# A change to a kernel

A Trainium2 kernel in raw Bass. Each change is traced through the code before it is run; then its result is given, and at the end why.

## The inputs

From the reference program:

~~~python
D_MODEL = 2048
BATCH = 1
SEQ = 256
DEPTH = 2
N_MIXERS = 2
N_DN_LAYERS = (DEPTH + 1) // 2
N_S5_LAYERS = DEPTH // 2
DN_K_HEADS = 16
DN_V_HEADS = 32
DN_HEAD_DIM = 128
DN_KEY_DIM = DN_K_HEADS * DN_HEAD_DIM
DN_VAL_DIM = DN_V_HEADS * DN_HEAD_DIM
DN_CONV_DIM = 2 * DN_KEY_DIM + DN_VAL_DIM
DN_CONV_K = 5
DN_CHUNK = 64
DN_IN_DIM = DN_CONV_DIM + DN_VAL_DIM + 4 * DN_V_HEADS
S5_GROUP = 16
S5_GROUPS = D_MODEL // S5_GROUP
S5_STATE = 64
S5_DT_MIN = 1e-3
S5_DT_MAX = 1e-1
FFN_HIDDEN = -(-8 * D_MODEL // (3 * 256)) * 256
RMS_EPS = 1e-6
kernel_name = "hybrid_deltanet_s5_encoder"
_drawn_inputs = setup_inputs
def setup_inputs(seed: int = 0) -> dict:
    key = jax.random.key(seed)
    ks = iter(jax.random.split(key, 40))
    nrm = lambda shape, s: jax.random.normal(next(ks), shape, jnp.float32) * s
    gain = lambda shape: 1.0 + nrm(shape, 0.05)
    D, F = D_MODEL, FFN_HIDDEN
    G, P, Q = S5_GROUPS, S5_STATE, S5_GROUP
    nd, ns = N_DN_LAYERS, N_S5_LAYERS
    return {
        "x": nrm((BATCH, SEQ, D), 1.0),
        "c": nrm((BATCH, D), 1.0),
        "mod_w": nrm((DEPTH, D, 6 * D), D ** -0.5),
        "mod_b": nrm((DEPTH, 6 * D), 0.01),
        "norm_pre_mix": gain((DEPTH, D)),
        "norm_post_mix": gain((DEPTH, D)),
        "norm_pre_ffn": gain((DEPTH, D)),
        "norm_post_ffn": gain((DEPTH, D)),
        "dn_w_in": nrm((nd, D, DN_IN_DIM), D ** -0.5),
        "dn_conv_w": nrm((nd, DN_CONV_K, DN_CONV_DIM), DN_CONV_K ** -0.5),
        "dn_a_log": jnp.log(jax.random.uniform(next(ks), (nd, 2, DN_V_HEADS), jnp.float32, 1.0, 16.0)),
        "dn_dt_bias": 1.0 + nrm((nd, 2, DN_V_HEADS), 0.1),
        "dn_norm_w": gain((nd, DN_HEAD_DIM)),
        "dn_w_out": nrm((nd, DN_VAL_DIM, D), DN_VAL_DIM ** -0.5),
        "s5_w_in": nrm((ns, D, D), D ** -0.5),
        "s5_lam_re": -0.5 * jnp.exp(nrm((ns, 2, G, P), 0.05)),
        "s5_lam_im": math.pi * jnp.arange(P, dtype=jnp.float32) + nrm((ns, 2, G, P), 0.05),
        "s5_log_step": jax.random.uniform(next(ks), (ns, 2, G), jnp.float32,
                                          math.log(S5_DT_MIN), math.log(S5_DT_MAX)),
        "s5_b_re": nrm((ns, 2, G, P, Q), (2 * Q) ** -0.5),
        "s5_b_im": nrm((ns, 2, G, P, Q), (2 * Q) ** -0.5),
        "s5_c_re": nrm((ns, 2, G, Q, P), (2 * P) ** -0.5),
        "s5_c_im": nrm((ns, 2, G, Q, P), (2 * P) ** -0.5),
        "s5_d": nrm((ns, D), 1.0),
        "s5_w_glu": nrm((ns, D, D), D ** -0.5),
        "s5_w_out": nrm((ns, D, D), D ** -0.5),
        "ffn_w_gate": nrm((DEPTH, D, F), D ** -0.5),
        "ffn_w_up": nrm((DEPTH, D, F), D ** -0.5),
        "ffn_w_down": nrm((DEPTH, F, D), F ** -0.5),
    }
def setup_inputs(seed=0):
    import zlib
    import numpy as np
    out = dict(_drawn_inputs(seed))
    spreads = {}
    factors = {'dn_dt_bias': 62.168,
     's5_lam_re': 200.0,
     'dn_a_log': 8.0,
     's5_lam_im': 28.664,
     's5_log_step': 38.072,
     's5_b_re': 38.264,
     's5_b_im': 38.4,
     's5_c_re': 38.632,
     's5_c_im': 38.16}
    for name, (base, spread) in spreads.items():
        noise = np.random.default_rng([zlib.crc32(name.encode()), seed]).standard_normal(out[name].shape)
        drawn = base * np.exp(spread * noise) if base else spread * noise
        out[name] = __import__('jax').numpy.asarray(drawn.astype(out[name].dtype))
    for name, factor in factors.items():
        out[name] = (out[name] * factor).astype(out[name].dtype)
    return out
~~~

## The kernel

This version passes the check below. Parts that the changes do not touch are left out, as marked.

~~~python
import math
from contextlib import ExitStack
import concourse.bass as bass
from concourse import mybir
ALU = mybir.AluOpType
ACT = mybir.ActivationFunctionType
F32 = mybir.dt.float32
F32R = mybir.dt.float32r
I32 = mybir.dt.int32
AX_X = mybir.AxisListType.X
ds = bass.ds
P = 128
# ... lines 13 to 19 left out
HEAD_LINKS = 44
S5_LINKS = 18
S5OUT = (14, 8, 19, 21)
class Chain:
# ... lines 24 to 29 left out
    def enter(self, i, per):
        self.off, self.start = i * per, self.n
    def leave(self, per, trips):
        assert self.n - self.start == per, (self.n - self.start, per)
        self.n, self.off = self.start + per * trips, 0
def trunk(nc, a, out):
# ... lines 36 to 39 left out
    VH = a["dn_a_log"].shape[2]
    KH = VH // 2
    DV = VH * P
    QOFF, KOFF, VOFF, ZOFF, ABOFF = 0, KH * P, 2 * KH * P, 2 * KH * P + DV, 2 * KH * P + 2 * DV
# ... lines 44 to 52 left out
    with ctx:
# ... lines 54 to 60 left out
        whi = sb("whi", 2 * TILE, F32R).rearrange("p (s n) -> p s n", s=2)
# ... lines 62 to 76 left out
        tbl = sb("tbl", 4 * 128).rearrange("p (k h u) -> p k h u", k=4, h=KH)
# ... lines 78 to 160 left out
        hi_ready = sem("hi_ready")
# ... lines 162 to 270 left out
        n_dout = n_head + PER_HEAD * KH
# ... lines 272 to 279 left out
        m_dout = m_head + 6 * KH
# ... lines 281 to 285 left out
        m_gu1 = m_sout + KT
        m_dn1 = m_gu1 + 2 * FT
        post_m = [m_gu0, m_sin, m_gu1, m_dn1 + FT]
        def slot_of(n0, j, ring):
            return (n0 + j) % ring
        def load(sp, n0, i, per, j, src, cols=TILE, view=None):
            s = slot_of(n0, j, RAW)
            if n0 + j >= RAW:
                sp.wait_ge(raw_used, i * per + (n0 + j - RAW + 1))
            dst = raw[:, s, :] if view is None else view(raw[:, s, :])
            sp.dma_start(dst, src).then_inc(raw_landed[s], 16)
        def cols_view(kts):
            return lambda v: v.rearrange("p (k n) -> p k n", k=kts)
        def load_cols(sp, n0, i, per, j, w, k0, kts, c0, width):
            load(sp, n0, i, per, j,
                 w[k0 * P:(k0 + kts) * P, ds(c0, width)].rearrange("(k p) n -> p k n", p=P), view=cols_view(kts))
        def load_rows(sp, n0, i, per, j, w, r0):
            load(sp, n0, i, per, j, w[ds(r0, P), :])
        def load_mod(sp, n0, i, per, j, layer, k, chunk):
            load(sp, n0, i, per, j, MODK[layer, ds(k * P, P), chunk * D:(chunk + 1) * D])
        def landed(eng, n0, i, per, j):
            s = slot_of(n0, j, RAW)
            eng.wait_ge(raw_landed[s], i * (per // RAW * 16) + 16 * ((n0 + j) // RAW + 1))
        def split_hi(act, n0, npr, j, m0, mpr, jm, i):
            landed(act, n0, i, npr, j)
            if m0 + jm >= 2 or not isinstance(i, int):
                act.wait_ge(w_used, i * mpr + (m0 + jm - 1))
            act.activation(whi[:, (m0 + jm) % 2, :], raw[:, slot_of(n0, j, RAW), :],
                           ACT.Identity).then_inc(hi_ready, 1)
        def split_lo(dve, n0, npr, j, m0, mpr, jm, i):
            dve.wait_ge(hi_ready, i * mpr + (m0 + jm + 1))
            dve.tensor_tensor(wlo[:, (m0 + jm) % 2, :], raw[:, slot_of(n0, j, RAW), :],
                              whi[:, (m0 + jm) % 2, :].bitcast(F32), ALU.subtract).then_inc(raw_used, 1)
        def mod_acc(dve, n0, i, per, j, acc, k):
            landed(dve, n0, i, per, j)
            if n0 + j > 0:
                dve.wait_ge(raw_used, i * per + (n0 + j))
            s = slot_of(n0, j, RAW)
            dve.scalar_tensor_tensor(out=acc, in0=raw[:, s, :], scalar=cond[:, ds(k, 1)], in1=acc,
                                     op0=ALU.mult, op1=ALU.add).then_inc(raw_used, 1)
        def split_ready(pe, n0, npr, j, m0, mpr, jm, i):
            pe.wait_ge(raw_used, i * npr + (n0 + j + 1))
        def three(pe, o, lh, ll, rh, rl, start, stop):
            pe.matmul(o, lh, rh, start=start, stop=False, skip_group_check=True)
            pe.matmul(o, lh, rl, start=False, stop=False, skip_group_check=True)
            return pe.matmul(o, ll, rh, start=False, stop=stop, skip_group_check=True)
        def fm_block(pe, o, s, c0, stride, kts, k0, first, last):
            for k in range(kts):
                c = k * stride + c0
                mm = three(pe, o, whi[:, s, c:c + P], wlo[:, s, c:c + P], hhi[:, k0 + k, :], hlo[:, k0 + k, :],
                           first and k == 0, last and k == kts - 1)
            return mm
        def tm_pass(pe, s, st, first, last):
            for c in range(NT):
                h, l = shi[:, st, c * P:(c + 1) * P], slo[:, st, c * P:(c + 1) * P]
                for n in range(4):
                    pe.matmul(ps[:, 4 * c + n, :], h, whi[:, s, n * 512:(n + 1) * 512], start=first, stop=False,
                              skip_group_check=True)
                for n in range(4):
                    pe.matmul(ps[:, 4 * c + n, :], h, wlo[:, s, n * 512:(n + 1) * 512], start=False, stop=False,
                              skip_group_check=True)
                for n in range(4):
                    mm = pe.matmul(ps[:, 4 * c + n, :], l, whi[:, s, n * 512:(n + 1) * 512], start=False, stop=last,
                                   skip_group_check=True)
            return mm
        def stage_hi(act, src, m0, mpr, jm, i):
            if m0 + jm >= 2 or not isinstance(i, int):
                act.wait_ge(w_used, i * mpr + (m0 + jm - 1))
            act.activation(shi[:, (m0 + jm) % 2, :], src, ACT.Identity)
        def stage_lo(dve, src, m0, mpr, jm, i):
            dve.wait_ge(hi_ready, i * mpr + (m0 + jm + 1))
            dve.tensor_tensor(slo[:, (m0 + jm) % 2, :], src, shi[:, (m0 + jm) % 2, :].bitcast(F32), ALU.subtract)
        def newton(ch, dve, y, x, t):
            ch.link(dve.tensor_scalar(y.bitcast(I32), x.bitcast(I32), -0.5, RSQRT_SEED, ALU.mult, ALU.add))
            for _ in range(3):
                ch.link(dve.tensor_tensor(t, y, y, ALU.mult))
                ch.link(dve.scalar_tensor_tensor(out=t, in0=t, scalar=-0.5, in1=x, op0=ALU.mult, op1=ALU.mult))
                ch.link(dve.scalar_tensor_tensor(out=y, in0=t, scalar=1.5, in1=y, op0=ALU.add, op1=ALU.mult))
        def bc(v, n):
            return v.unsqueeze(2).to_broadcast([P, v.shape[1], n])
        def rep(v, n):
            return v.unsqueeze(1).to_broadcast([P, n, v.shape[1]])
        def norm_col(which, layer):
            at = (which * 2 + layer) * KT
            return normc[:, at:at + KT]
        SUB = [dict(layer=s // 2, pre=0 if s % 2 == 0 else 2, post=1 if s % 2 == 0 else 3,
                    sh=0 if s % 2 == 0 else 3, sc=1 if s % 2 == 0 else 4, gt=2 if s % 2 == 0 else 5)
               for s in range(4)]
        gwrow_of = [gwrow_mix, gwrow_ffn, gwrow_mix, gwrow_ffn]
        def mod_cols(layer, chunk):
            return modc[:, layer, chunk * KT:(chunk + 1) * KT]
        FINALS = [(0, [0, 1], macc), (0, [2, 3], macc), (0, [4, 5], macc), (1, [0, 1, 2, 3], macc4),
# ... lines 378 to 382 left out
        def _(sp):
# ... lines 384 to 405 left out
            with sp.Fori(0, KT - 1) as k:
# ... lines 407 to 419 left out
            with sp.Fori(0, KH) as h:
# ... lines 421 to 431 left out
            def gateup(n0, layer, loops):
# ... lines 433 to 437 left out
                if lm:
                    with sp.Fori(0, lm) as i:
# ... lines 440 to 444 left out
                with sp.Fori(0, lp) as i:
                    for r in range(2):
                        pair(n1, i, 8, 4 * r, i * 512 + (r * 256 + lm * 512))
            def down(n0, w, kts, lm, layer):
                if lm:
                    with sp.Fori(0, lm) as i:
# ... lines 451 to 456 left out
                if kts // 4 > lm:
                    with sp.Fori(0, kts // 4 - lm) as i:
# ... lines 459 to 467 left out
            def square(n0, w):
                with sp.Fori(0, 4) as i:
# ... lines 470 to 500 left out
        def plan(n0, m0, kts, lm):
            out_, i, its = [], 0, kts // 4
            while i < its:
                per = 8 if i < lm else 4
                end = i + 1 if i in (0, its - 1) else (min(lm, its - 1) if i < lm else its - 1)
                out_.append((n0, m0 + 4 * i, 4 * i, end - i, per, i == 0, end == its))
# ... lines 507 to 511 left out
        def run(eng, trips, body):
            if trips == 1:
                body(0)
            else:
                with eng.Fori(0, trips) as i:
                    body(i)
        @block.tensor
        def _(pe):
# ... lines 520 to 540 left out
            def token_major(n0, m0, kts, lm):
                for nb, mb, _, trips, per, first, last in plan(n0, m0, kts, lm):
# ... lines 543 to 548 left out
            def half_tile(h, k, prev):
                j, half = k // 2, k % 2
                s = (m_head + j) % 2
                if half == 0:
                    split_ready(pe, n_head, PER_HEAD, j, m_head, 6, j, h)
                if j < 2:
                    if k == 0 and prev:
                        pe.wait_ge(cbuf_ready, h * 2 - 1)
                    mm = fm_block(pe, ps[:, QK_BANK, j * T:(j + 1) * T], s, half * 8 * P, P, 8, 8 * half,
                                  half == 0, half == 1)
                elif j < 4:
                    if k == 4 and prev:
                        pe.wait_ge(cbuf_ready, h * 2)
                    mm = fm_block(pe, ps[:, V_BANK, half * T:(half + 1) * T], s, half * P, 2 * P, 8, 8 * (j - 2),
                                  j == 2 and half == 0, j == 3)
                else:
                    if k == 8 and prev:
                        pe.wait_ge(zg_ready, h)
                    for kt in range(8):
                        kk = 8 * (j - 4) + kt
                        mm = three(pe, ps[:, Z_BANK, half * T:(half + 1) * T],
                                   hhi[:, kk, half * P:(half + 1) * P], hlo[:, kk, half * P:(half + 1) * P],
                                   whi[:, s, kt * 2 * P:(kt + 1) * 2 * P], wlo[:, s, kt * 2 * P:(kt + 1) * 2 * P],
                                   j == 4 and half == 0 and kt == 0, j == 5 and kt == 7)
# ... lines 573 to 600 stand in the diff
                    for u in range(4):
                        mm = pe.transpose(ps[:, TT[d], u * P:(u + 1) * P], Sm[:, 4 * d + u, :], ident)
                    mm.then_inc(t0_ps, 1)
                for l in range(LV):
                    for d in range(2):
                        if l == 0:
                            pe.wait_ge(t0_ready, h * 2 + (d + 1))
                        else:
                            pe.wait_ge(t_ready, at_level(h, l - 1, d))
                        for u in range(4):
                            mm = pe.matmul(ps[:, XY[d], u * 64:(u + 1) * 64], Bm[:, 4 * d + u, :],
                                           changed(Tm[:, 4 * d + u:4 * d + u + 1, :], l, d)[:, 0],
                                           start=True, stop=True)
                        mm.then_inc(x_ps, 1)
                    for d in range(2):
                        pe.wait_ge(xm_ready, at_level(h, l, d))
                        if l > 0:
                            pe.wait_ge(s_ready, at_level(h, l - 1, d))
                        for u in range(4):
                            mm = pe.matmul(ps[:, XY[d], 256 + u * 64:256 + (u + 1) * 64], Sm[:, 4 * d + u, :],
                                           Xm[:, d, u, :], start=True, stop=True)
                        mm.then_inc(y_ps, 1)
                    for d in range(2):
                        pe.wait_ge(t_ready, at_level(h, l, d))
# ... lines 625 to 631 stand in the diff
                        mm = pe.matmul(ps[:, XY[d], v * P:(v + 1) * P], Sm[:, 4 * d + 2 * v + d, :],
                                       Vb[:, 4 * d + 2 * v + d, :], start=True, stop=True)
                    mm.then_inc(u0_ps, 1)
                pe.wait_ge(ktail_ready, h + 1)
                for d in range(2):
                    pe.wait_ge(u0_ready, h * 2 + (d + 1))
                    for v in range(2):
                        mm = pe.matmul(ps[:, TT[d], v * P:(v + 1) * P], Kt[:, d, v, :],
                                       Vn[:, 4 * d + 2 * v + d, :], start=True, stop=True)
                    mm.then_inc(st_ps, 1)
                for d in range(2):
                    pe.wait_ge(st_ready, h * 2 + (d + 1))
                    state = Ssb[:, d, :, :].rearrange("p v i -> p (v i)")
                    pe.matmul(ps[:, XY[d], 256:512], qkT[:, 3 - d, :], state, start=True, stop=True)\
                        .then_inc(ks_ps, 1)
                    pe.matmul(ps[:, TT[d], 256:512], qkT[:, 1 - d, :], state, start=True, stop=True)\
                        .then_inc(ks_ps, 1)
                for d in range(2):
                    pe.wait_ge(r1_ready, h * 2 + (d + 1))
                    for v in range(2):
                        mm = pe.matmul(ps[:, XY[d], v * P:(v + 1) * P], Sm[:, 4 * d + 2 * v + 1 - d, :],
                                       R1[:, d, v, :], start=True, stop=True)
                    mm.then_inc(v1_ps, 1)
                pe.wait_ge(aqk_ready, h * 2 + 2)
                pe.wait_ge(v1_ready, h * 2 + 2)
                for u in range(4):
                    for d in range(2):
# ... lines 659 to 664 stand in the diff
                mm.then_inc(oT_ps, 1)
            def pair_gemm(nb, nper, jn, mb, mper, jm, i, bank):
                for j in range(2):
                    split_ready(pe, nb, nper, jn + j, mb, mper, jm + j, i)
                    for b in range(2):
                        mm = fm_block(pe, ps[:, bank, b * T:(b + 1) * T], (mb + jm + j) % 2, b * P, 2 * P, 8, 8 * j,
                                      j == 0 and b == 0, j == 1)
                    mm.then_inc(w_used, 1)
            def gateup(n0, m0, q0, lm, lp):
                def pairs(i, nb, nper, mb, q):
                    for r in range(2):
                        jn = (nper // 2) * r
                        pe.wait_ge(gate_used, i * 2 + (q + r + 1))
                        pair_gemm(nb, nper, jn, mb, 8, 4 * r, i, r)
                        pe.wait_ge(hid_ready, i * 2 + (q + r + 1))
                        pair_gemm(nb, nper, jn + 2, mb, 8, 4 * r + 2, i, 2 + r)
                if lm:
                    with pe.Fori(0, lm) as i:
                        pairs(i, n0, 16, m0, q0)
                with pe.Fori(0, lp) as i:
                    pairs(i, n0 + 16 * lm, 8, m0 + 8 * lm, q0 + 2 * lm)
            def square(n0, m0, q0):
                with pe.Fori(0, 4) as i:
                    for r in range(2):
                        pe.wait_ge(fm_done, i * 2 + (q0 + r + 1))
                        pair_gemm(n0, 4, 2 * r, m0, 4, 2 * r, i, r)
# ... lines 691 to 710 left out
            with pe.Fori(0, KH - 1) as h:
                core(h, lambda k: half_tile(h + 1, k, True))
            core(KH - 1, lambda k: None)
            pe.wait_ge(oT_ready, KH)
# ... lines 715 to 784 left out
            with pe.Fori(0, NJ) as j:
# ... lines 786 to 801 left out
        def _(pool):
            ch = Chain(pool, pools)
            def select(view, pattern, base, cm, op=ALU.is_ge, fill=0.0):
                ch.link(pool.affine_select(out=view, in_=view, compare_op=op, fill=fill, base=base,
                                           pattern=pattern, channel_multiplier=cm))
            pool.memset(small, 0.0).then_inc(consts_ready, 1)
            ch.link(pool.memset(ones, 1.0))
            ch.link(pool.memset(ident, 0.0))
# ... lines 810 to 812 left out
            ch.link(pool.memset(mkq[:, :, 0, :], 1.0))
            ch.link(pool.memset(mkq[:, :, 1, :], DK_SCALE))
# ... lines 815 to 818 left out
            ch.link(pool.memset(m1, 0.0))
# ... lines 820 to 822 left out
            ch.link(pool.memset(mlv, -1.0))
# ... lines 824 to 837 left out
            def core(h, later):
                if later:
                    pool.wait_ge(oss_ready, h)
                    pool.wait_ge(og_ready, h)
                    pool.wait_ge(oT_ps, h)
                for d in range(2):
                    for dst, src in ((grow, g_rows), (brow, b_rows)):
                        pool.dma_start(dst[:, 4 * d:4 * d + 4, :].rearrange("p (v c) i -> p v (c i)", v=2),
                                       src[ds(h * 2 + d * VH, 2), :].partition_broadcast(P)).then_inc(rows_landed, 16)
                if later:
                    pool.wait_ge(tt_ps, h * (2 * LV))
                for d in range(2):
                    pool.wait_ge(e_ready, h * 2 + (d + 1))
                    pool.wait_ge(rows_landed, h * 64 + 64)
                    pool.tensor_tensor(Bm[:, 4 * d:4 * d + 4, :], eD[:, d * 512:(d + 1) * 512].rearrange("p (u i) -> p u i", u=4),
                                       brow[:, 4 * d:4 * d + 4, :], ALU.mult).then_inc(eb_ready, 1)
                for d in range(2):
                    pool.wait_ge(km_ready, h + 1)
                    for v in range(2):
                        mm = pool.tensor_tensor(Aqk[:, 4 * d + 2 * v:4 * d + 2 * v + 2, :], km[:, d, 1, :, :],
                                                eD[:, d * 512 + v * 256:d * 512 + (v + 1) * 256].rearrange("p (u i) -> p u i", u=2),
                                                ALU.mult)
                    mm.then_inc(aqk_ready, 1)
            core(0, False)
            with pool.Fori(0, KH - 1) as h:
                core(h + 1, True)
# ... lines 864 to 871 left out
            ch.link(pool.memset(gmask, 0.0))
            for sgn in range(2):
                for e in range(2):
                    v = gmask[64 * e:64 * e + 64, sgn, :].rearrange("p (g e c) -> p g e c", g=4, e=2)[:, :, e, :]
                    ch.link(pool.memset(v, 1.0 if sgn == 0 else -1.0))
            ch.link(pool.iota(iota, pattern=[[1, T]], base=0, channel_multiplier=0,
                              allow_small_or_imprecise_dtypes=True))
            pool.sem_inc(s5_act, 1)
            with pool.Fori(0, NJ) as j:
# ... lines 881 to 904 left out
        def _(act):
            ch = Chain(act, acts)
# ... lines 907 to 927 left out
            def stream(n0, m0, kts, lm, src):
                for nb, mb, kb_, trips, per, first, last in plan(n0, m0, kts, lm):
# ... lines 930 to 939 left out
            def gateup(n0, m0, q0, lm, lp):
                def pairs(i, nb, nper, mb, q):
                    for r in range(2):
                        jn = (nper // 2) * r
                        for j in range(4):
                            split_hi(act, nb, nper, jn + j, mb, 8, 4 * r + j, i)
                            if j == 3:
                                gate_tanh_of(i * 2 + (q + r), r, i * 8 + (mb + 4 * r + 2))
                if lm:
                    with act.Fori(0, lm) as i:
                        pairs(i, n0, 16, m0, q0)
                with act.Fori(0, lp) as i:
                    pairs(i, n0 + 16 * lm, 8, m0 + 8 * lm, q0 + 2 * lm)
            def head_hi(h, j):
                split_hi(act, n_head, PER_HEAD, j, m_head, 6, j, h)
            def core(h, nxt):
                act.wait_ge(w_used, h * 6 + (m_head + 2))
                act.wait_ge(o_ps, h)
                for edge in (slice(0, PAD), slice(PAD + T, 2 * PAD + T)):
                    act.activation(cbuf[:, :, edge], ones[:, 0:4 * PAD].rearrange("p (t n) -> p t n", t=4), IDT,
                                   scale=0.0)
                act.activation(cbuf[:, 0:2, PAD:PAD + T], ps[:, QK_BANK, :].rearrange("p (t n) -> p t n", t=2),
                               IDT).then_inc(cbuf_ready, 1)
# ... lines 963 to 981 stand in the diff
                    act.wait_ge(de_ready, h + 1)
                    act.activation(eD[:, d * 512:(d + 1) * 512], eD[:, d * 512:(d + 1) * 512], ACT.Exp).then_inc(e_ready, 1)
                act.wait_ge(e_ready, h * 2 + 2)
                for d in range(2):
                    for v in range(2):
# ... lines 987 to 993 stand in the diff
                                   IDT).then_inc(t0_ready, 1)
                for l in range(LV):
                    for d in range(2):
                        act.wait_ge(tt_ps, at_level(h, l, d))
# ... lines 998 to 1006 stand in the diff
                                   ps[:, XY[d], 0:256].rearrange("p (v i) -> p v i", v=2), IDT).then_inc(u0_ready, 1)
                for d in range(2):
                    act.wait_ge(ks_ps, h * 4 + (2 * d + 2))
                    for v in range(2):
                        u = 4 * d + 2 * v + 1 - d
                        m = act.activation(QSs[:, 2 * v + 1 - d, :], ps[:, TT[d], 256 + v * P:256 + (v + 1) * P], IDT,
                                           scale=cols[:, 3, u:u + 1])
                    m.then_inc(qs_ready, 1)
                for d in range(2):
                    act.wait_ge(v1_ps, h * 2 + (d + 1))
                    act.activation(Vn[:, 4 * d:4 * d + 4, :].rearrange("p (v c) i -> p v c i", v=2)[:, :, 1 - d, :],
                                   ps[:, XY[d], 0:256].rearrange("p (v i) -> p v i", v=2), IDT).then_inc(v1_ready, 1)
                act.wait_ge(o_ready, h + 1)
                act.wait_ge(ss_ready, h + 1)
                for u in range(4):
                    m = act.activation(junk[:, u * P:(u + 1) * P], Osb[:, u, :], ACT.Square, accum_out=small[:, 48 + u:49 + u])
                m.then_inc(oss_ready, 1)
                act.wait_ge(oT_ps, h + 1)
                act.activation(oT[:, ds(h * 2, 2), :], ps[:, TT[0], :].rearrange("p (v t) -> p v t", v=2), IDT,
                               scale=misc[:, 32:33]).then_inc(oT_ready, 1)
            act.sem_inc(fm_done, 2)
            act.wait_ge(params_ready, 1)
            ch.link(act.activation(cond, misc[:, 0:KT], ACT.Tanh, scale=0.5))
            act.wait_ge(mod_ready, 1)
            pre_norm(0)
            split_hi(act, n_ab, 1, 0, m_ab, 1, 0, 0)
            act.wait_ge(ab_dve, 1)
            act.activation(abw[:, 2, :], abw[:, 1, :], ACT.Tanh, scale=0.5)
            ch.link(act.activation(abw[:, 3, :], abw[:, 0, :], ACT.Abs))
            act.activation(small[:, 2:3], small[:, 0:1], ACT.Exp)
            act.activation(abw[:, 3, :], abw[:, 3, :], ACT.Exp, scale=-1.0).then_inc(ab_act, 1)
            act.wait_ge(ab_dve, 2)
            act.activation(abw[:, 5, :], abw[:, 4, :], ACT.Ln).then_inc(ab_act, 1)
            act.wait_ge(tbl_ready, 1)
# ... lines 1041 to 1049 stand in the diff
            pre_norm(1)
            gateup(n_gu0, m_gu0, 0, LOOPM, 3)
            act.wait_ge(hid_ready, 2 + FT // 2)
            stream(n_dn0, m_dn0, FT, LOOPM, hid)
            post(1)
            pre_norm(2)
            def square(n0, m0, q0, evacuate):
                with act.Fori(0, 4) as i:
                    for r in range(2):
                        for j in range(2):
                            split_hi(act, n0, 4, 2 * r + j, m0, 4, 2 * r + j, i)
                        act.wait_ge(w_used, i * 4 + (m0 + 2 * r + 2))
                        evacuate(i, r)
            act.wait_ge(x_stored, 32)
            square(n_sin, m_sin, 0, lambda i, r: act.activation(
                uT[:, ds(i * 4 + 2 * r, 2), :], ps[:, r, :].rearrange("p (b t) -> p b t", b=2), IDT).then_inc(fm_done, 1))
            act.wait_ge(s5_dve_a, 1)
            act.activation(s5w[:, 5, :], s5w[:, 3, :], ACT.Tanh, scale=0.5).then_inc(s5_act_a, 1)
            act.wait_ge(s5_dve_a, 2)
            act.activation(s5w[:, 9, :], s5w[:, 8, :], ACT.Sin, scale=TWO_PI)
            act.activation(s5w[:, 10, :], s5w[:, 8, :], ACT.Sin, scale=TWO_PI / 2).then_inc(s5_act_a, 1)
            with act.Fori(0, NJ) as j:
# ... lines 1072 to 1108 left out
        def _(dve):
            ch = Chain(dve, dves)
            link = ch.link
# ... lines 1112 to 1127 left out
            def post(s, eps):
# ... lines 1129 to 1131 left out
                newton(ch, dve, small[:, 18:20], small[:, 16:18], small[:, 20:22])
# ... lines 1133 to 1141 left out
            def pre_norm(s):
# ... lines 1143 to 1147 left out
                newton(ch, dve, small[:, 28:30], small[:, 26:28], small[:, 30:32])
# ... lines 1149 to 1156 left out
            def stream(n0, m0, kts, lm, src, acc, mods):
                for nb, mb, kb_, trips, per, first, last in plan(n0, m0, kts, lm):
# ... lines 1159 to 1172 left out
                dve.wait_ge(gate_used, q + 3)
                dve.wait_ge(w_used, m_done)
                tt(hid[:, ds(jq * 2, 2), :], ftt[:, r, :].rearrange("p (b t) -> p b t", b=2),
                   ps[:, 2 + r, :].rearrange("p (b t) -> p b t", b=2), ALU.mult).then_inc(hid_ready, 1)
            def gateup(n0, m0, q0, lm, lp):
                def tiles(i, nb, nper, mb, r):
                    jn = (nper // 2) * r
                    for j in range(4):
                        split_lo(dve, nb, nper, jn + j, mb, 8, 4 * r + j, i)
                    if nper == 16:
                        for c in range(4):
                            mod_acc(dve, nb, i, 16, jn + 4 + c, macc4[:, c, :], i * 2 + r)
                def pairs(i, nb, nper, mb, q):
                    for r in range(2):
                        tiles(i, nb, nper, mb, r)
                        gate_up_out(i * 2 + (q + r), r, i * 2 + (q - q0 + r), i * 8 + (mb + 4 * r + 4))
                if lm:
                    with dve.Fori(0, lm) as i:
                        pairs(i, n0, 16, m0, q0)
                with dve.Fori(0, lp) as i:
                    pairs(i, n0 + 16 * lm, 8, m0 + 8 * lm, q0 + 2 * lm)
            def head_lo(h, j):
# ... lines 1195 to 1201 stand in the diff
                link(dve.tensor_copy(convh[:, 2:4, :].rearrange("p t j -> p j t"), convw[:, :, ds(h * 2 + 2 * KH, 2)]))
# ... lines 1203 to 1209 stand in the diff
                    y = yact[:, t * T:(t + 1) * T]
                    link(ts(y, cbuf[:, t, 0:T], convh[:, t, 0:1], None, ALU.mult))
                    for j in range(1, CK):
                        m = stt(out=y, in0=cbuf[:, t, j:j + T], scalar=convh[:, t, j:j + 1], in1=y,
# ... lines 1214 to 1221 stand in the diff
                dve.wait_ge(z_tanh, h + 1)
                zview = lambda v: v.rearrange("p (c v i) -> p v c i", c=2, v=2)
                for v in range(2):
# ... lines 1225 to 1231 stand in the diff
                    m = ts(eD[:, u * P:(u + 1) * P], grow[:, u, :], cols[:, 0, u:u + 1], 0.0, ALU.subtract, ALU.min)
                m.then_inc(de_ready, 1)
                dve.wait_ge(ss_ready, h + 1)
                link(ts(small[:, 36:40], small[:, 32:36], 4.0 * EPS, None, ALU.add))
                newton(ch, dve, small[:, 40:44], small[:, 36:40], small[:, 44:48])
                tt(qkn, ps[:, TT[0], :].rearrange("p (u i) -> p u i", u=4), bc(small[:, 40:44], P),
                   ALU.mult).then_inc(qkn_ready, 1)
                for d in range(2):
# ... lines 1240 to 1252 stand in the diff
                    for v in range(2):
                        u = 4 * d + 2 * v
                        m = tt(Bm[:, u:u + 2, :], Bm[:, u:u + 2, :], km[:, d, 0, :, :], ALU.mult)
                    link(m)
                    link(tt(Sm[:, 4 * d:4 * d + 4, :], Bm[:, 4 * d:4 * d + 4, :], rep(m1[:, d, :], 4), ALU.mult))
                    tt(Sm[:, 4 * d:4 * d + 4, :], Sm[:, 4 * d:4 * d + 4, :], rep(ident, 4), ALU.add).then_inc(s0_ready, 1)
                for l in range(LV):
                    for d in range(2):
                        dve.wait_ge(x_ps, at_level(h, l, d))
                        tt(Xm[:, d, :, :], ps[:, XY[d], 0:256].rearrange("p (u n) -> p u n", u=4),
                           rep(mlv[:, l, d, :], 4), ALU.mult).then_inc(xm_ready, 1)
                    for d in range(2):
                        dve.wait_ge(y_ps, at_level(h, l, d))
                        t = changed(Tm[:, 4 * d:4 * d + 4, :], l, d)
# ... lines 1267 to 1277 stand in the diff
                for d in range(2):
                    dve.wait_ge(ks_ps, h * 4 + (2 * d + 1))
                    for v in range(2):
                        u = 4 * d + 2 * v + 1 - d
# ... lines 1282 to 1288 stand in the diff
                dve.wait_ge(oss_ready, h + 1)
                link(ts(small[:, 52:56], small[:, 48:52], 1.0 / P, EPS, ALU.mult, ALU.add))
                newton(ch, dve, small[:, 56:60], small[:, 52:56], small[:, 44:48])
                dve.wait_ge(o_ready, h + 1)
                link(tt(Osb, Osb, bc(small[:, 56:60], P), ALU.mult))
                tt(Osb, Osb, zg, ALU.mult).then_inc(og_ready, 1)
            dve.sem_inc(gate_used, 2)
            dve.sem_inc(hid_ready, 2)
            dve.wait_ge(params_T, 1)
            dve.tensor_copy(normc, ps[:, 0, 0:P])
            dve.tensor_copy(modb[:, 0, :], ps[:, 0, P:P + 96])
            dve.tensor_copy(modb[:, 1, :], ps[:, 0, 2 * P:2 * P + 96])
            link(dve.tensor_copy(misc, ps[:, 0, 3 * P:3 * P + 33]))
            cw = convw.rearrange("p j t -> p (j t)")
            dve.tensor_copy(cw[:, 0:P], ps[:, 1, 0:P])
            dve.tensor_copy(cw[:, P:2 * P], ps[:, 1, P:2 * P])
            dve.tensor_copy(cw[:, 2 * P:320], ps[:, 1, 2 * P:2 * P + 64])
            dve.tensor_scalar(small[:, 60:61], ones[:, 0:1], math.pi / 2, None, ALU.mult)
            ts(misc[:, 32:33], misc[:, 32:33], 0.5, None, ALU.mult).then_inc(params_ready, 1)
            dve.wait_ge(acts, 1)
            link(stt(out=cond, in0=cond, scalar=1.0, in1=misc[:, 0:KT], op0=ALU.add, op1=ALU.mult))
            link(ts(cond, cond, 0.5, None, ALU.mult))
# ... lines 1311 to 1313 left out
            with dve.Fori(0, KT - 1) as k:
# ... lines 1315 to 1337 left out
                    lo, hi = c * P, (c + 1) * P
                    src = abw[r0:r0 + 64, 0, lo:hi]
                    dst = abw[r0:r0 + 64, 1, lo:hi]
                    if d == 1:
                        src, dst = src[:, ::-1], dst[:, ::-1]
                    m = dve.tensor_tensor_scan(dst, ones[r0:r0 + 64, 0:1].to_broadcast([64, P]), src, 0.0,
                                               ALU.mult, ALU.add)
            m.then_inc(ab_dve, 1)
            dve.wait_ge(gT_ps, 1)
            for d in range(2):
                for c in range(NT):
                    out4 = lambda kind: tbl[:, kind, :, :].rearrange("p h (d v c) -> p d c h v", d=2, v=2)[:, d, c]
                    for n, kind, r0 in ((c, 0, 64 * d + 32), (2 + c, 2, 64 * d)):
                        m = dve.tensor_copy(out4(kind), ps[:, 5, n * P + r0:n * P + r0 + 32].rearrange("p (h v) -> p h v", v=2))
            link(m)
            link(ts(tbl[:, 1, :, :], tbl[:, 2, :, :], 0.5, None, ALU.mult))
            dve.sem_inc(tbl_ready, 1)
            dve.wait_ge(ab_act, 3)
            link(stt(out=tbl[:, 2, :, :], in0=tbl[:, 2, :, :], scalar=-1.0, in1=tbl[:, 3, :, :], op0=ALU.mult, op1=ALU.mult))
            link(ts(tbl[:, 3, :, :], tbl[:, 3, :, :], DK_SCALE, None, ALU.mult))
            dve.wait_ge(macc_zero, 2)
            for j in range(6):
# ... lines 1360 to 1369 stand in the diff
            dve.wait_ge(macc_zero, 3)
            stream(n_dout, m_dout, VH, LOOPM, oT, macc, True)
            post(0, EPS)
            finish_mod(2)
            pre_norm(1)
            gate_rows(1)
            dve.wait_ge(macc_zero, 4)
            gateup(n_gu0, m_gu0, 0, LOOPM, 3)
            finish_mod(3)
            dve.wait_ge(macc_zero, 5)
            stream(n_dn0, m_dn0, FT, LOOPM, hid, macc4, True)
            post(1, 4.0 * EPS)
            finish_mod(4)
            pre_norm(2)
            def square(n0, m0, evacuate):
                with dve.Fori(0, 4) as i:
                    for r in range(2):
                        for j in range(2):
                            split_lo(dve, n0, 4, 2 * r + j, m0, 4, 2 * r + j, i)
                        evacuate(i, r)
            square(n_sin, m_sin, lambda i, r: None)
            W = lambda n: s5w[:, n, :]
# ... lines 1392 to 1454 left out
            with dve.Fori(0, NJ) as j:
                ch.enter(j, S5_LINKS)
# ... lines 1457 to 1506 left out
                ch.leave(S5_LINKS, NJ)
# ... lines 1508 to 1543 left out
~~~

## The check

Each version is built for the chip and then run in the instruction-level simulator with its race detector on. The run must end, and the outputs must be finite and agree with the reference within bounds. A version can fail by a data race, a semaphore race, a deadlock, NaN or inf, wrong values, a read of memory that it has not written, or a refusal by the build. The simulator fills memory that was never written with NaN and refuses most reads of bytes that still belong to an earlier tile.

## Change 1, to the kernel above

~~~diff
--- before.py
+++ after.py
@@ -573,28 +573,28 @@
                 if half == 1:
                     mm.then_inc(w_used, 1)
             def core(h, nxt):
-                nxt(0)
-                nxt(1)
-                nxt(2)
+                for k in range(5):
+                    nxt(k)
                 pe.wait_ge(act_done, h + 1)
                 for u in range(4):
                     pe.transpose(ps[:, TT[0], u * P:(u + 1) * P], yact[:, u * P:(u + 1) * P], ident)
                 for u in range(4):
                     mm = pe.transpose(ps[:, TT[1], u * P:(u + 1) * P], yact[:, (4 + u) * P:(5 + u) * P], ident)
                 mm.then_inc(tok_ps, 1)
-                nxt(3)
+                for k in range(5, 8):
+                    nxt(k)
                 pe.wait_ge(qkn_ready, h + 1)
                 for u in range(4):
                     mm = pe.transpose(ps[:, XY[0], u * P:(u + 1) * P], qkn[:, u, :], ident)
                 mm.then_inc(qkT_ps, 1)
-                nxt(4)
                 pe.wait_ge(qkT_ready, h + 1)
                 for m in range(2):
                     for c in range(NT):
                         mm = pe.matmul(ps[:, K_BANK, (2 * m + c) * P:(2 * m + c + 1) * P], qkT[:, 2 + c, :],
                                        qkT[:, 2 - 2 * m + c, :], start=True, stop=True)
                 mm.then_inc(kk_ps, 1)
-                nxt(5)
+                nxt(8)
+                nxt(9)
                 for d in range(2):
                     pe.wait_ge(s0_ready, h * 2 + (d + 1))
                     pe.wait_ge(vb_ready, h + 1)
@@ -625,7 +625,6 @@
                         for u in range(4):
                             mm = pe.transpose(ps[:, TT[d], u * P:(u + 1) * P], Tm[:, 4 * d + u, :], ident)
                         mm.then_inc(tt_ps, 1)
-                    nxt(6 + l)
                 for d in range(2):
                     pe.wait_ge(s_ready, at_level(h, LV - 1, d))
                     for v in range(2):
@@ -659,6 +658,8 @@
                         mm = pe.matmul(ps[:, K_BANK, u * P:(u + 1) * P], Aqk[:, 4 * d + u, :], Vn[:, 4 * d + u, :],
                                        start=d == 0, stop=d == 1)
                 mm.then_inc(o_ps, 1)
+                nxt(10)
+                nxt(11)
                 pe.wait_ge(og_ready, h + 1)
                 for u in range(4):
                     mm = pe.transpose(ps[:, TT[0], u * P:(u + 1) * P], Osb[:, u, :], ident)
@@ -963,19 +964,20 @@
                 act.wait_ge(w_used, h * 6 + (m_head + 4))
                 act.activation(cbuf[:, 2:4, PAD:PAD + T], ps[:, V_BANK, :].rearrange("p (t n) -> p t n", t=2),
                                IDT).then_inc(cbuf_ready, 1)
-                nxt(0)
+                nxt(1)
+                nxt(2)
                 act.wait_ge(conv_done, h + 1)
                 act.activation(eD, yact, ACT.Tanh, scale=0.5).then_inc(silu_tanh, 1)
                 act.wait_ge(w_used, h * 6 + (m_head + 6))
                 act.activation(zth.rearrange("p u i -> p (u i)"), ps[:, Z_BANK, :], ACT.Tanh, scale=0.5).then_inc(z_tanh, 1)
-                nxt(1)
+                nxt(3)
                 act.wait_ge(tok_ps, h + 1)
                 act.wait_ge(oss_ready, h)
                 for u in range(4):
                     m = act.activation(junk[:, u * P:(u + 1) * P], ps[:, TT[0], u * P:(u + 1) * P], ACT.Square,
                                        accum_out=small[:, 32 + u:33 + u])
                 m.then_inc(ss_ready, 1)
-                nxt(2)
+                nxt(4)
                 act.wait_ge(qkT_ps, h + 1)
                 act.activation(qkT.rearrange("p u i -> p (u i)"), ps[:, XY[0], :], IDT).then_inc(qkT_ready, 1)
                 for d in range(2):
@@ -987,7 +989,6 @@
                         col = (4 * d + 2 * v + d) * P + (P - 1) * (1 - d)
                         m = act.activation(Kt[:, d, v, :], qkn[:, 2 + d, :], IDT, scale=eD[:, col:col + 1])
                 m.then_inc(ktail_ready, 1)
-                nxt(3)
                 for d in range(2):
                     act.wait_ge(t0_ps, h * 2 + (d + 1))
                     act.activation(Tm[:, 4 * d:4 * d + 4, :].rearrange("p u i -> p (u i)"), ps[:, TT[d], :],
@@ -998,9 +999,9 @@
                         act.activation(Sm[:, 4 * d:4 * d + 4, :].rearrange("p u i -> p (u i)"), ps[:, TT[d], :],
                                        IDT).then_inc(s_ready, 1)
                     if l == 0:
-                        nxt(4)
-                    if l == 2:
                         nxt(5)
+                    if l == 3:
+                        nxt(6)
                 for d in range(2):
                     act.wait_ge(u0_ps, h * 2 + (d + 1))
                     act.activation(Vn[:, 4 * d:4 * d + 4, :].rearrange("p (v c) i -> p v c i", v=2)[:, :, d, :],
@@ -1041,9 +1042,11 @@
             act.activation(tbl[:, 3, :, :], tbl[:, 0, :, :], ACT.Exp).then_inc(ab_act, 1)
             for j in range(6):
                 head_hi(0, j)
+            head_hi(1, 0)
             act.wait_ge(rows_stored, 64)
-            with act.Fori(0, KH - 1) as h:
-                core(h, lambda j: head_hi(h + 1, j))
+            with act.Fori(0, KH - 2) as h:
+                core(h, lambda j: head_hi(h + 1, j) if j < 6 else head_hi(h + 2, 0))
+            core(KH - 2, lambda j: head_hi(KH - 1, j) if j < 6 else None)
             core(KH - 1, lambda j: None)
             stream(n_dout, m_dout, VH, LOOPM, oT)
             post(0)
@@ -1195,7 +1198,6 @@
                 split_lo(dve, n_head, PER_HEAD, j, m_head, 6, j, h)
             def head_mod(h, j):
                 mod_acc(dve, n_head, h, PER_HEAD, 6 + j, macc[:, j, :], h)
-            CHAIN_PER_HEAD = HEAD_LINKS
             def load_convw(h):
                 for t, first in ((0, 0), (1, KH)):
                     dve.tensor_copy(convh[:, t, :], convw[:, :, ds(h + first, 1)].rearrange("p j o -> p (j o)"))
@@ -1203,7 +1205,6 @@
             def core(h, nxt, mod):
                 load_convw(h)
                 dve.tensor_copy(cols, tbl[:, :, ds(h, 1), :].rearrange("p k o u -> p k (o u)"))
-                nxt(0)
                 for t in range(4):
                     if t % 2 == 0:
                         dve.wait_ge(cbuf_ready, h * 2 + (t // 2 + 1))
@@ -1214,8 +1215,10 @@
                                 op0=ALU.mult, op1=ALU.add)
                         if j < CK - 1:
                             link(m)
+                    if t == 1:
+                        nxt(1)
                 m.then_inc(conv_done, 1)
-                nxt(1)
+                nxt(2)
                 dve.wait_ge(silu_tanh, h + 1)
                 dve.wait_ge(conv_done, h + 1)
                 stt(out=yact, in0=eD, scalar=1.0, in1=yact, op0=ALU.add, op1=ALU.mult).then_inc(act_done, 1)
@@ -1225,7 +1228,7 @@
                     m = stt(out=zg[:, 2 * v:2 * v + 2, :], in0=zth.rearrange("p (c v) i -> p v c i", v=2)[:, v],
                             scalar=1.0, in1=zview(ps[:, Z_BANK, :])[:, v], op0=ALU.add, op1=ALU.mult)
                 m.then_inc(zg_ready, 1)
-                nxt(2)
+                nxt(3)
                 dve.wait_ge(rows_landed, h * 64 + 64)
                 dve.wait_ge(act_done, h + 1)
                 for u in range(8):
@@ -1240,13 +1243,13 @@
                     m = tt(Vb[:, 4 * d:4 * d + 4, :], ps[:, TT[1], :].rearrange("p (u i) -> p u i", u=4),
                            bc(cols[:, 1, 4 * d:4 * d + 4], P), ALU.mult)
                 m.then_inc(vb_ready, 1)
+                nxt(4)
                 dve.wait_ge(kk_ps, h + 1)
                 for d in range(2):
                     for m_ in range(2):
                         m = tt(km[:, d, m_, :, :], ps[:, K_BANK, m_ * 256:(m_ + 1) * 256].rearrange("p (c i) -> p c i", c=2),
                                rep(mkq[:, d, m_, :], 2), ALU.mult)
                 m.then_inc(km_ready, 1)
-                nxt(3)
                 dve.wait_ge(km_ready, h + 1)
                 for d in range(2):
                     dve.wait_ge(eb_ready, h * 2 + (d + 1))
@@ -1267,11 +1270,11 @@
                         tt(t, t, ps[:, XY[d], 256:512].rearrange("p (u n b) -> p u n b", u=4, b=2 << l),
                            ALU.add).then_inc(t_ready, 1)
                     if l == 0:
-                        nxt(4)
-                    if l == 2:
                         nxt(5)
-                    if l == 4:
-                        mod(0)
+                    if l in (1, 2):
+                        mod(l - 1)
+                    if l == 3:
+                        nxt(6)
                 for d in range(2):
                     dve.wait_ge(st_ps, h * 2 + (d + 1))
                     dve.tensor_copy(Ssb[:, d, :, :].rearrange("p v i -> p (v i)"), ps[:, TT[d], 0:256]).then_inc(st_ready, 1)
@@ -1282,7 +1285,6 @@
                         m = stt(out=R1[:, d, v, :], in0=ps[:, XY[d], 256 + v * P:256 + (v + 1) * P],
                                 scalar=cols[:, 2, u:u + 1], in1=Vb[:, u, :], op0=ALU.mult, op1=ALU.add)
                     m.then_inc(r1_ready, 1)
-                mod(1)
                 dve.wait_ge(o_ps, h + 1)
                 dve.wait_ge(qs_ready, h * 2 + 2)
                 tt(Osb, ps[:, K_BANK, :].rearrange("p (u i) -> p u i", u=4), QSs, ALU.add).then_inc(o_ready, 1)
@@ -1360,10 +1362,12 @@
                 head_lo(0, j)
             for j in range(2):
                 head_mod(0, j)
-            with dve.Fori(0, KH - 1) as h:
-                ch.enter(h, CHAIN_PER_HEAD)
-                core(h, lambda j: head_lo(h + 1, j), lambda j: head_mod(h + 1, j))
-                ch.leave(CHAIN_PER_HEAD, KH - 1)
+            head_lo(1, 0)
+            with dve.Fori(0, KH - 2) as h:
+                ch.enter(h, HEAD_LINKS)
+                core(h, lambda j: head_lo(h + 1, j) if j < 6 else head_lo(h + 2, 0), lambda j: head_mod(h + 1, j))
+                ch.leave(HEAD_LINKS, KH - 2)
+            core(KH - 2, lambda j: head_lo(KH - 1, j) if j < 6 else None, lambda j: head_mod(KH - 1, j))
             core(KH - 1, lambda j: None, lambda j: None)
             finish_mod(1)
             gate_rows(0)
~~~

### Trace

1. Hunks in diff order.
 - PE `core`: half-tiles k=0..4 now run before `act_done`, 5..7 after `tok_ps`, 8..9 after `kk_ps`, and 10..11 after `o_ps`. The call inside the level loop goes. Banks touched are QK, V and Z; semaphores are `w_used`, `raw_used`, `cbuf_ready` and `zg_ready`.
 - ACT `core`: tiles 1,2 follow the cbuf copies, 3 follows `z_tanh`, 4 follows `ss_ready`, 5 comes at l=0 and call 6 at l=3. Buffer `whi`, semaphore `hi_ready`.
 - ACT prologue: `head_hi(1, 0)` is added. The loop has KH-2 trips, then `core(KH-2)` is peeled.
 - DVE `core`: tile 1 comes inside the convolution after t=1, 2 after `conv_done`, 3 after `zg_ready`, 4 after `vb_ready`, 5 at l=0, mods at l=1,2, call 6 at l=3. It touches `wlo`, `raw` and `macc`.
 - DVE prologue: `head_lo(1, 0)` is added, with the same peeling; `CHAIN_PER_HEAD` becomes `HEAD_LINKS`.

2. Coverage of tiles. Call 6 in core h makes tile (h+2,0); calls 1..5 make (h+1,1..5).
 - Start: the prologue makes (0,0..5) and (1,0). Core 0 makes (1,1..5),(2,0).
 - Middle: core 7 makes (8,1..5),(9,0).
 - Last: with KH=16 the loop ends at h=13, making (14,1..5),(15,0). Peeled core(14) makes (15,1..5), and its call 6 returns None. Core(15) makes none.
 - PE consumes (h+1, 0..5) by k=0..11 for h=0..14. Every tile is made once on both engines, in the order in which it is consumed.

3. Is the shared count `raw_used` still in raw order? DVE issues local indices 1,2,3,4,5, then mods 6,7, then 8 (the next head's 0). In the prologue it is 0..5, 6, 7, 8. `mod_acc` waits `raw_used, i * per + (n0 + j)`: for (h+1,6) that is n_head+8(h+1)+6, exactly the number consumed after tile 5. Mod 7 waits for one more. Thus the `macc` accumulation is ordered and no threshold is met by a wrong tile.

4. Is a `whi` slot overwritten too early? `split_hi` waits `w_used, i * mpr + (m0 + jm - 1)`, so the tile two back must be finished.
 - (h+1,1) needs (h,5): k=11 of the previous PE core.
 - (h+1,2) needs (h+1,0): k=1.
 - 3 needs tile 1: k=3. 4 needs tile 2: k=5. 5 needs tile 3: k=7.
 - (h+2,0) needs (h+1,4): k=9. Threshold 6(h+2)+m_head-1 is what tile 4's increment produces.
 Since 6 is even, the slots alternate correctly. Tile (h+1,5) sits in the other slot until k=10,11. `wlo` is covered because `split_lo` waits `hi_ready`, which follows the same `w_used` wait.

5. Deadlock at the start of a core? PE k=0 needs (h+1,0), made in the previous core, and `cbuf_ready` 2(h+1)-1 = 2h+1, ACT's first copy. ACT then needs only old tiles and k=1 for its call 2. PE k=2,3 need DVE's tile 1; DVE has waited only `cbuf_ready` 2h+1 there, and `hi_ready` comes from ACT call 1. PE k=4 needs `cbuf_ready` 2h+2 and tile 2, which DVE does after the convolution. ACT finishes call 2 before it waits on `conv_done`, so PE, ACT and DVE form no cycle.

6. Middle of a core. ACT call 3 needs k=3, already past. DVE call 3 comes before its `ss_ready` wait, so PE can run k=5,6,7 after `tok_ps`. ACT call 4 needs k=5, which PE runs before waiting on `qkn_ready`. DVE call 4 precedes its `kk_ps` wait; ACT has call 4 before `qkT_ps`. Hence k=8,9, after `kk_ps`, find tile 4 available. No engine waits on a later instruction of its peer.

7. Level loop. LV is not printed, but the old `nxt(6 + l)` covered halves 6..11, so LV=6 and l=3 exists. DVE call 5 comes after both `t_ready` increments of l=0. ACT reaches its call 5 after `tt_ps` at l=0, which PE supplies from those `t_ready` values. At l=3 the same holds, and ACT's `w_used` wait is for k=9, before the levels. PE k=10,11 need only tile 5, made at l=0.

8. Could the raw ring stall it? A load waits `raw_used, i * per + (n0 + j - RAW + 1)`. The load for (h+2,0) needs index 8(h+2)-RAW used, an index in head h+1 for RAW from 1 to 8, and DVE consumes all of those without needing (h+2,0). The exact RAW and the SP loop are left out; this argument needs no more than the load order. The prologue's `head_hi(1, 0)` needs PE to finish (0,4). PE's prologue body is unseen, but `half_tile` with prev false waits only on tiles, and `core(0)` already starts at head 1. ACT's `rows_stored` wait still follows it.

9. PSUM conflict questions. QK: k=0 waits for ACT's copy. V: k=4 waits `cbuf_ready` 2h+2. Z: k=8 waits `zg_ready` h+1, and DVE's zg read itself follows `z_tanh`, so both readers are done. k=10,11 continue the Z accumulation; only j=4, half 0, kt=0 starts it, and nothing else printed writes Z in between. ACT reads Z in the next core after `w_used` h*6+m_head+6. The Trainium skill's PSUM page says two engines on one bank and quadrant collide; each pair here has a semaphore between.

10. Did the removed PE work hide an ordering? At l+1, x matmuls wait `t_ready`, after DVE's reads of XY[d]; y matmuls wait `xm_ready` and `s_ready`, after ACT's read of TT[d]. u0 waits `s_ready` at LV-1. Osb transposes wait `og_ready`, downstream of `qs_ready`. None relied on `split_ready`.

11. DVE same-engine hazards. `nxt(0)` stood between the `cols` copy and the convolution. `convh` is still linked, and conv links complete before `cols` is read. At t=1 the last stt is unlinked, but `split_lo` writes only `wlo`, and `conv_done` is waited on before `yact` is updated. The skill's warning about same-engine read-after-write is respected.

12. Link count. No `ch.link` moves; `split_lo` and `mod_acc` make none. So each core still has 44, `leave(HEAD_LINKS, KH - 2)` adds 14 trips, and peeled core(14) continues with fixed offsets as core(15) did. ACT's printed `core` has no links.

13. Weighing. No fault was found. The riskiest new access is ACT's write of (h+2,0) into `whi` at l=3 while tile (h+1,5) is still unused; `act.wait_ge(w_used, i * mpr + (m0 + jm - 1))` closes it, with k=9 issued before the levels. The residual doubt lies in the unseen SP and PE prologue lines. The forecast is a pass.

Verdict before the run: it passes the check (chance of passing: 88 in 100).

### Result

The version failed with a data race.

~~~text
RaceCondition: Single-core race (core 0)
WRITE(whi) without proper synchronization with prior op READ(whi) which is PE instruction #342, but this WRITE is only synchronized with PE instructions through #315.
Prior Instruction I-1246 :  PE Matmult out=[dt.float32@ps_set+1280:[[4096, 128], [1, 256]]] in=[dt.float32r@whi_set+2048:[[4096, 128], [1, 256]], dt.float32r@hlo_set+128:[[4096, 128], [1, 128]]] start_tensor_calc=False stop_tensor_calc=False tile_size=(128, 128) tile_position=(0, 0) 
Current Instruction I-6141 : ACT Activation wait:S[raw_landed1]>=336 out=[dt.float32r@whi_set+2048:[[4096, 128], [1, 2048]]] in=[dt.float32@raw_set+2048:[[4096, 128], [1, 2048]], 0, 1, 0] func=ActivationFunctionType.Identity  update:S[hi_ready]++1
~~~

## Trying a fix

The unprotected ACT write targets `whi` slot 1. PE #342 is the third matmul of half 1, kt 0, of a j=4 tile (bank 2, `hlo_set+128`), its 27th, so #315 is likely tile 3's last, already awaited by `head_hi(0, 5)`. The new line `head_hi(1, 0)` should wait for `w_used` at m_head+5, but `split_hi` guards that wait with `m0 + jm >= 2 or not isinstance(i, int)`. Tile 4 in slot 1 makes m_head odd, likely 1; with integer i=1 the guard is then false and no wait is emitted. The kernel's loop passed a register, which forced it. A repair must count `i * mpr` in the guard. `stage_hi` carries the same slip, so both guards are mended; the prologue call stays.

~~~diff
--- before.py
+++ after.py
@@ -309,5 +309,5 @@
         def split_hi(act, n0, npr, j, m0, mpr, jm, i):
             landed(act, n0, i, npr, j)
-            if m0 + jm >= 2 or not isinstance(i, int):
+            if not isinstance(i, int) or i * mpr + m0 + jm >= 2:
                 act.wait_ge(w_used, i * mpr + (m0 + jm - 1))
             act.activation(whi[:, (m0 + jm) % 2, :], raw[:, slot_of(n0, j, RAW), :],
@@ -350,5 +350,5 @@
             return mm
         def stage_hi(act, src, m0, mpr, jm, i):
-            if m0 + jm >= 2 or not isinstance(i, int):
+            if not isinstance(i, int) or i * mpr + m0 + jm >= 2:
                 act.wait_ge(w_used, i * mpr + (m0 + jm - 1))
             act.activation(shi[:, (m0 + jm) % 2, :], src, ACT.Identity)
~~~

`head_hi(1, 0)` now waits until PE has finished tile (0,4), which closes the `whi` race; `split_lo` follows through `hi_ready`, so `wlo` is covered too. The added wait needs only tiles 0 to 4 of head 0, already split, so a deadlock is unlikely. Calls with i=0 or a register keep their waits. The residual risk is a fault later in the rescheduled cores, since the run stopped in the prologue. Chance of passing: 88 in 100.

The patched version passed the check.

The run confirms that the missing wait was the fault: the patched version passes, though it was not run on a chip. The patch cures it. It gives up the unsafe overlap of the prologue's prefetch with tile (0,4); the rescheduling stays. The line that sets `m_head` is left out, but slot 1 makes it odd, and the mended guard adds a wait at `head_hi(1, 0)` only if `m_head` is below 2, so the pass bears out the value 1. The `stage_hi` hunk was not tested alone, so its need is not proven. The word "must" above is too strong: an explicit wait for `w_used` at `m_head + 5` before `head_hi(1, 0)` would order the same write without a change to the guard.

## Why change 1 failed

A buffer slot may be rewritten only after its last reader has finished. Before the change, the one static `head_hi` call with j=0 was for head 0, whose slot had no earlier user, and later heads passed a loop variable. A chip could be harmed (not run): the Trainium skill's architecture page says engines run in parallel and synchronize only through semaphores, so ACT may replace weights that PE still needs.

The trace in hindsight. Step 4 went wrong. It says "`split_hi` waits `w_used, i * mpr + (m0 + jm - 1)`" and drops the `if` above that line. It was assumed that every call emits the wait, and the added static call was not evaluated.

Two other statements fall with it. Step 4's "`wlo` is covered" fails for `head_lo(1, 0)`, because `hi_ready` there follows no wait for tile (0,4). Step 8's "needs PE to finish (0,4)" is false for the failing version and true only of the patched version.

Step 13 names this same wait as its closing line; that holds for the access named there, whose index is a loop variable. Step 13 is wrong, though, to call that access the riskiest and to find no fault: the added call `head_hi(1, 0)`, printed in the diff, was the unguarded one.

To carry over. When a change peels or prefetches a loop iteration with a constant index, evaluate each helper's build-time guard for that call and confirm that each wait that the call needs is emitted, as well as that its threshold is right.
